# A change to a kernel

A Trainium2 kernel in raw Bass. Each change is traced through the code before it is run; then its result is given, and at the end why.

## The inputs

From the reference program:

~~~python
D_MODEL = 1024
BATCH = 1
SEQ = 512
DEPTH = 2
GRID_W = 64
CTX_LEN = 256
EPS = 1e-6
F32 = jnp.float32
HEAD_DIM = 64
GROUP_W = D_MODEL // 2
D_FF = 256 * ((8 * D_MODEL // 3 + 255) // 256)
N_MOD = 9
NA_HEADS = GROUP_W // HEAD_DIM
NA_WIN_R = 8
NA_WIN_C = 16
NA_QBLK = 16
NA_STRIP = NA_QBLK + NA_WIN_C
SSD_HEADS = GROUP_W // HEAD_DIM
SSD_P = HEAD_DIM
SSD_GROUPS = 2
SSD_STATE = 128
SSD_CONV = 4
SSD_CHUNK = 128
SSD_CONV_CH = GROUP_W + 2 * SSD_GROUPS * SSD_STATE
LRU_W = GROUP_W
LRU_BLOCKS = LRU_W // HEAD_DIM
LRU_BS = LRU_W // LRU_BLOCKS
LRU_CONV = 4
LRU_C = 8.0
DIFF_HEADS = GROUP_W // (2 * HEAD_DIM)
DIFF_QBLK = 128
ROPE_BASE = 10000.0
AB_SPLITS = (GROUP_W, GROUP_W, GROUP_W, GROUP_W, SSD_CONV_CH, 2 * SSD_HEADS)
AB_IN = sum(AB_SPLITS)
CD_SPLITS = (LRU_W, LRU_W, GROUP_W, GROUP_W, GROUP_W)
CD_IN = sum(CD_SPLITS)
kernel_name = 'hybrid_na_ssd_rglru_diffattn_prefix_dit'
~~~

The reference program's inputs, by name, type and shape:

~~~text
x: float32 [1, 512, 1024]
c: float32 [1, 1024]
ctx: float32 [1, 256, 1024]
c_ctx: float32 [1024]
w_mod: float32 [2, 1024, 9216]
b_mod: float32 [2, 9216]
norm_g: float32 [2, 3, 1024]
ffn_w1: float32 [2, 2, 1024, 2816]
ffn_w3: float32 [2, 2, 1024, 2816]
ffn_w2: float32 [2, 2, 2816, 1024]
ab_w_in: float32 [1, 1024, 3088]
ab_w_out: float32 [1, 1024, 1024]
na_q_g: float32 [1, 64]
na_k_g: float32 [1, 64]
na_rpb: float32 [1, 8, 15, 31]
ssd_conv_w: float32 [1, 4, 1024]
ssd_conv_b: float32 [1, 1024]
ssd_dt_bias: float32 [1, 2, 8]
ssd_a_log: float32 [1, 2, 8]
ssd_d: float32 [1, 8]
ssd_norm_g: float32 [1, 512]
cd_w_in: float32 [1, 1024, 2560]
cd_w_out: float32 [1, 1024, 1024]
lru_conv_w: float32 [1, 4, 512]
lru_conv_b: float32 [1, 512]
lru_wa: float32 [1, 2, 8, 64, 64]
lru_ba: float32 [1, 2, 512]
lru_wx: float32 [1, 2, 8, 64, 64]
lru_bx: float32 [1, 2, 512]
lru_lambda: float32 [1, 2, 512]
diff_q_g: float32 [1, 64]
diff_k_g: float32 [1, 64]
diff_lambda: float32 [1, 4, 64]
diff_subln_g: float32 [1, 128]
~~~

## The kernel

This version passes the check below. Parts that the changes do not touch are left out, as marked.

~~~python
from contextlib import ExitStack
import numpy as np
import concourse.bass as bass
import concourse.mybir as mybir
from concourse.alu_op_type import AluOpType as ALU
F32 = mybir.dt.float32
F32R = mybir.dt.float32r
ACT = mybir.ActivationFunctionType
AX = mybir.AxisListType
P = 128
D = 1024
NLAT, NCTX = 512, 256
T = NLAT + NCTX
KC = D // P
DFF = 2816
FC = DFF // P
FH = FC // 2
NMT = 9 * KC
# ... lines 19 to 21 left out
LT = NLAT // P
GRID_W, ROWS = 64, 8
SEGS = ((0, NLAT, 0), (NLAT, T, 1))
# ... lines 25 to 30 stand in the diff
RPB_RUN = 7 * RPB_ROW + 32 + 16
RPB_LEN = RPB_PAD + 8 * RPB_HEAD + 48
LAM_INIT = 0.8 - 0.6 * float(np.exp(-0.3))
# ... lines 34 to 36 left out
UP, DOWN = 2 * FH, KC
# ... lines 38 to 52 left out
NPAR = _c
CCOL = {n: (i * P, (i + 1) * P) for i, n in enumerate(("ident", "ones", "blk", "trif", "trib", "swap"))}
NCON = 6 * P
def build(nc, dr, upto=99):
    ctx = ExitStack()
    with ctx:
        arena0 = 2048
        def at(name, shape, word, dt=F32):
            return nc.alloc_sbuf_tensor_at(name, shape, dt, offset=arena0 + 4 * word)
        w = 0
        x = at("x", [P, KC, T], w); w += KC * T
        XH = w
# ... lines 65 to 67 left out
        H = w
# ... lines 69 to 72 left out
        raw = [at(f"raw{s}", [P, FH * P], w + s * FH * P) for s in range(2)]; w += 2 * FH * P
# ... lines 74 to 84 left out
        con = at("con", [P, NCON], w); w += NCON
        par = at("par", [P, NPAR], w); w += (NPAR + 7) // 8 * 8
        M = at("M", [P, 2 * NMT, 2], w); w += 4 * NMT
        modA = at("modA", [P, 6, KC, 2], w); w += 6 * KC * 2
        modG = at("modG", [P, 6, KC, 2], w); w += 6 * KC * 2
        sc = at("sc", [P, KC, 2], w); w += 2 * KC
        eps = at("eps", [P, 1], w); w += 8
        mcol = at("mcol", [P, 3, 2], w); w += 8
        FREE = w
        LIMIT = (229368 - arena0) // 4
        def cst(n):
# ... lines 96 to 102 stand in the diff
        kq = at("kq", [P, 8, T], w); w += 8 * T
        zs = at("zs", [P, 4, T], w); w += 4 * T
        cv = at("cv", [P, 8, T], w); w += 8 * T
        dtT = at("dtT", [16, T], H + 8 * T)
        VT0 = w
        vT = at("vT", [P, 4, T], w); w += 4 * T
        assert w <= MR + 3 * D
# ... lines 110 to 112 left out
        vsa = at("vsa", [P, 6, 512], XH + 4 * T)
# ... lines 114 to 173 left out
        G = [ctx.enter_context(nc.psum_tensor(f"G{s}", [P, 1024], F32)) for s in range(2)]
        NP = ctx.enter_context(nc.psum_tensor("NP", [P, 1024], F32))
        B67 = ctx.enter_context(nc.psum_tensor("B67", [P, 1024], F32))
# ... lines 177 to 188 stand in the diff
        scb0_landed, scb0_ready, scb_landed, scb_ready = (sem("scb0_landed"), sem("scb0_ready"), sem("scb_landed"),
                                                          sem("scb_ready"))
        sc_ready, eps_set, prep_done = sem("sc_ready"), sem("eps_set"), sem("prep_done")
        sq_done, ssq_acc, norm_sum, norm_ln, rstd_ready = (sem("sq_done"), sem("ssq_acc"), sem("norm_sum"),
                                                           sem("norm_ln"), sem("rstd_ready"))
        v_ready, aff_done, xn_hi, xn_ready = sem("v_ready"), sem("aff_done"), sem("xn_hi"), sem("xn_ready")
# ... lines 195 to 197 left out
        coef = small("coef", [P, 8, 8])
# ... lines 199 to 207 left out
        wdt_landed, wdt_hi, wdt_lo, dt_mm, dt_copied, dt_turned, dt_abs, dt_exp, dt_set, dve_chain = (
            sem(n) for n in ("wdt_landed", "wdt_hi", "wdt_lo", "dt_mm", "dt_copied", "dt_turned", "dt_abs", "dt_exp", "dt_set", "dve_chain"))
        qg_set, kq_sq, kq_sum, kq_ln, kq_rs, kq_done = (sem(n) for n in ("qg_set", "kq_sq", "kq_sum", "kq_ln", "kq_rs", "kq_done"))
# ... lines 211 to 219 stand in the diff
                             "st_mm", "hm_set", "h_set"))
        r_mm, d_ready, l_ready, e_ready, m_ready, xdt_ready, y_mm, y_read, gz_done = (
            sem(n) for n in ("r_mm", "d_ready", "l_ready", "e_ready", "m_ready", "xdt_ready", "y_mm", "y_read", "gz_done"))
        cb_set, gsq_done, gn_sum, gn_ln, gn_rs, vg_ready, gcat_hi, ssd_cat = (
# ... lines 224 to 234 stand in the diff
        SCHED = []
        for p_ in range(5):
            if p_ < 4:
# ... lines 238 to 248 left out
        NU = 40
        def strip(ap, n, width, c0):
            return ap.rearrange("p (r w) -> p r w", w=GRID_W)[:, :, c0:c0 + width]
        def vtile(g):
# ... lines 253 to 258 stand in the diff
            def load(t, slot, n, src, nk):
                if not (isinstance(t, int) and t < 2):
                    sp.wait_ge(lo_done, t - 1)
                sp.dma_start(raw[slot][:, 0:nk * P], src).then_inc(raw_landed[slot], 16)
            def load_tiles(base, count, dram, nk, row0=0):
                with sp.Fori(0, count // 2) as i:
                    for s in range(2):
                        src = dram[bass.ds(i * 2 + (row0 + s), 1)].rearrange("a p n -> (a p) n")
                        if base == 0:
                            sp.wait_ge(lo_done, i * 2 + (s + 1))
                            src = dram[bass.ds(i * 2 + (row0 + s + 2), 1)].rearrange("a p n -> (a p) n")
                            sp.dma_start(raw[s][:, 0:nk * P], src).then_inc(raw_landed[s], 16)
                        else:
                            load(i * 2 + (base + s), s, None, src, nk)
            def load_ffn(f, base):
                for h in range(2):
                    b = base + h * (UP + DOWN)
                    r = (f * 2 + h) * UP
                    if b == 0:
                        load_tiles(0, UP - 2, dr["w13"], KC, r)
# ... lines 279 to 298 stand in the diff
                load_tiles(AB, AB_IN_T, dr["abin"], KC)
                sp.wait_ge(kq_done, 8)
                for r in range(ROWS):
                    base = dr["rpb"]
                    src = bass.AP(tensor=base.tensor, offset=RPB_PAD + (7 - r) * RPB_ROW - 1,
                                  ap=[[RPB_LEN, 16], [RPB_HEAD, 8], [1, RPB_RUN]])
                    sp.dma_start(rb[16 * r:16 * r + 16, :, :], src).then_inc(rb_landed, 16)
                sp.wait_ge(cv_ready, 8)
                sp.dma_start(namask[:], dr["mask"]).then_inc(mask_landed, 16)
                load_tiles(ABO, AB_OUT_T, dr["about"], KC)
# ... lines 309 to 313 left out
            if upto >= 3:
                load_tiles(CD, 2, dr["cdin"], KC)
                sp.wait_ge(psum_free[0], CD // 2)
                sp.wait_ge(psum_free[1], CD // 2)
                sp.dma_start(rope[:], dr["rope"]).then_inc(rope_landed, 16)
                load_tiles(CD + 2, CD_IN_T - 2, dr["cdin"], KC, 2)
                sp.wait_ge(kq_done, 16)
                sp.dma_start(lruw[:].rearrange("p a n -> p (a n)"), dr["lruw"]).then_inc(lruw_landed, 16)
                load_tiles(CDO, CD_OUT_T, dr["cdout"], KC)
                load_ffn(3, BASE["ffn3"])
            for s in range(2):
                sp.wait_ge(psum_free[s], fin // 2)
            sp.dma_start(dr["out"], x[:, :, 0:NLAT] if upto >= 3 else x[:]).then_inc(out_stored, 16)
            sp.wait_ge(out_stored, 16)
        @block.tensor
        def _(pe):
# ... lines 330 to 349 left out
            def ffn(f, n, base, segs):
                for h in range(2):
# ... lines 352 to 357 left out
                    def pair(i):
                        for s in range(2):
                            gemm(i * 2 + (b + s), s, i + b // 2, KC, xh, xl, segs, xn if s == 0 else None)
# ... lines 361 to 368 left out
            def ab_in_pe():
                b = AB
                for c in range(AB_IN_T):
# ... lines 372 to 381 left out
                    if c == 10:
                        pe.wait_ge(wdt_lo, 1)
                        for k in range(KC):
                            wk = slice(16 * k, 16 * k + 16)
# ... lines 386 to 395 left out
            def na_pe():
# ... lines 397 to 399 left out
                for g in range(10):
# ... lines 401 to 405 left out
                    for c in range(4):
                        src = (vst[g % 2][:, P * c:P * c + P] if g < 8
# ... lines 408 to 477 left out
            def ssd_pe():
                pe.wait_ge(cv_ready, 8)
                for q in range(9):
# ... lines 481 to 484 left out
                    for c in range(4):
                        tt = q if q < 6 else 2 * (q - 6) + c // 2
                        src = cv[:, c if q < 6 else 4 + c % 2, P * tt:P * tt + P]
# ... lines 488 to 510 left out
                def prep_y(u):
                    tt, g, st = u // 2, u % 2, u % 2
# ... lines 513 to 530 left out
                def y(u):
                    tt, g, st = u // 2, u % 2, u % 2
# ... lines 533 to 577 left out
            def cd_in_pe():
                for c in range(CD_IN_T):
# ... lines 580 to 600 left out
                    if 0 <= i < 8:
# ... lines 602 to 606 left out
                        src = k2[:, i, 0:NLAT] if i < 4 else q2[:, i - 4, :]
                        pe.matmul((B6, B7)[i % 2], cst("swap"), src, start=True, stop=True).then_inc(rope_mm, 1)
            def cd_mid_pe():
# ... lines 610 to 637 left out
                def turn(a):
                    pe.wait_ge(w_done, a + 1)
                    if a:
                        pe.wait_ge(wt_ready, a)
                    for k in range(NT):
                        mm = pe.transpose(NP[:, P * k:P * k + P], wb[a % 2][:, P * k:P * k + P], cst("ident"))
                    mm.then_inc(tr2_done, 1)
                def values(a):
                    pe.wait_ge(wt_ready, a + 1)
# ... lines 647 to 652 left out
                    mm.then_inc(pv2_done, 1)
# ... lines 654 to 670 left out
            def cd_out_pe():
                def ready(k):
                    if k == 0:
                        pe.wait_ge(cd_cat, 4)
# ... lines 675 to 677 left out
                    gemm(CDO + c, c % 2, (CDO + c) // 2, KC, xh, xl, LSEG, ready if c == 0 else None)
            def cd_pe():
                cd_in_pe()
# ... lines 681 to 695 stand in the diff
                ab_pe()
            if upto >= 2:
                norm(2, SEGS)
# ... lines 699 to 711 left out
        def _(act):
            def split_hi(t, slot, n, nk):
                act.wait_ge(raw_landed[slot], n * 16 + 16)
                if not (isinstance(t, int) and t < 2):
                    act.wait_ge(mm_done, t - 1)
                act.activation(wh[slot][:, 0:nk * P], raw[slot][:, 0:nk * P], ACT.Copy).then_inc(hi_done, 1)
# ... lines 718 to 729 left out
            def load_scb(n):
                act.dma_start(scb[:], dr["ccb"]).then_inc(scb_landed, 16)
                act.wait_ge(scb_landed, 16 * n)
                act.activation(scb[:], scb[:], ACT.Silu).then_inc(scb_ready, 1)
            def up(b, hb, look, mods, ns):
                def pair(i, nk, mods=None, more=False):
                    split_hi(i * 2 + (b + 2), 0, i + (b // 2 + 1), nk)
                    act.wait_ge(mm_done, i * 2 + (b + 1))
                    if not (isinstance(i, int) and i == 0 and b == 0):
                        act.wait_ge(psum_free[1], i + b // 2)
                    act.activation(g1s[:, 0:ns], G[0][:, 0:ns], ACT.Silu).then_inc(psum_free[0], 1)
                    split_hi(i * 2 + (b + 3), 1, i + (b // 2 + 1), nk)
                    act.wait_ge(psum_free[1], i + (b // 2 + 1))
                    act.activation(hh[:, bass.ds(i, 1), 0:ns].rearrange("p a n -> p (a n)"), hf[:, 0:ns],
                                   ACT.Copy).then_inc(h_hi, 1)
                    if mods is not None:
                        sum_mods(i + mods)
                        if more:
                            load_mods(i + (mods + 1))
# ... lines 749 to 837 left out
            def na_act():
# ... lines 839 to 841 left out
                def expo(u):
# ... lines 843 to 845 left out
                    st = nst[:, u % 4, :]
# ... lines 847 to 860 left out
                def out_hi(gi):
                    act.wait_ge(ot_done, gi + 1)
                    src = (B6, B7)[gi % 2].rearrange("p (c t) -> p c t", c=4)
# ... lines 864 to 874 left out
            def ssd_act():
# ... lines 876 to 882 left out
                for u in range(12):
                    st = u % 2
                    act.wait_ge(d_ready, 8 * (u + 1))
                    for d in range(2):
                        act.activation(sL[st][d][:], sL[st][d][:], ACT.Exp).then_inc(l_ready, 1)
# ... lines 888 to 905 left out
            def cd_in_act():
# ... lines 907 to 914 left out
                def add_bias(i):
                    act.wait_ge(conv_done, 8 + i + 1)
                    for a, e, o in ((0, NLAT, 0), (NLAT, T, 3)):
                        ins = act.activation(xc[:, i, a:e], cb[i % 2][:, a + o:e + o], ACT.Identity,
                                             bias=pr("lcb")[:, i:i + 1])
                    ins.then_inc(cv_ready, 1)
                for c in range(CD_IN_T):
                    t, s = CD + c, c % 2
                    split_hi(t + 2, s, (t + 2) // 2, KC)
                    if c == 2:
                        act.wait_ge(coef_abs, 1)
                        act.activation(coef[:, 1, :], coef[:, 0, :], ACT.Exp, scale=-1.0).then_inc(coef_exp, 1)
                        act.wait_ge(dl_set, 2)
                        act.activation(dl[:, 2:4], dl[:, 0:2], ACT.Exp).then_inc(dl_exp, 1)
                    if 4 <= c < 7:
                        for tt in (2 * c - 8, 2 * c - 7):
                            act.wait_ge(v2_done, tt + 1)
                            act.activation(vtok[:, tt, :], (B6, B7)[tt % 2], ACT.Copy).then_inc(v2_ready, 1)
                    if 4 <= c < 12:
# ... lines 934 to 946 left out
                    if 12 <= c < 16:
# ... lines 948 to 952 left out
                        act.activation(pad[i % 2][:, 517:517 + NCTX], G[s][:, NLAT:T], ACT.Copy).then_inc(psum_free[s], 1)
# ... lines 954 to 957 left out
                    if c >= 16:
                        act.wait_ge(mm_done, t + 1)
                        act.activation(gate[:, c - 16, :], G[s][:, 0:NLAT], ACT.Gelu_apprx_tanh).then_inc(psum_free[s], 1)
            def cd_mid_act():
                act.wait_ge(coef_set, 1)
                def gates(p_):
                    for d in range(2):
                        for g, (dst, bias) in enumerate(((lR, "lba"), (lI, "lbx"))):
                            act.wait_ge(gate_mm, 4 * p_ + 2 * d + g + 1)
                            if p_:
                                act.wait_ge(lru_h, p_)
# ... lines 969 to 981 left out
                def hi(p_):
                    act.wait_ge(lru_o, p_ + 1)
                    act.activation(xh[:, p_, 0:NLAT], hsum[:, p_, :], ACT.Copy).then_inc(lru_hi, 1)
                def att(a):
                    if a < NA2:
                        for s in range(2):
                            act.wait_ge(max2_ready, 2 * a + s + 1)
                            if a >= 2:
                                act.wait_ge(w_done, a - 1)
                            act.activation(pb[a % 2][s][:], G[s][:, 0:T], ACT.Exp, bias=st2[:, a % 4, s:s + 1],
                                           accum_out=st2[:, a % 4, 2 + s:3 + s]).then_inc(p2_ready, 1)
                    if 2 <= a <= NA2 + 1:
                        act.wait_ge(tr2_done, a - 1)
                        if a >= 4:
                            act.wait_ge(pv2_done, a - 3)
                        act.activation(wtb[a % 2][:], NP[:, 0:T], ACT.Copy).then_inc(wt_ready, 1)
# ... lines 998 to 1019 left out
                for qt in range(4):
                    act.wait_ge(ov_ready, qt + 1)
                    act.activation(xh[:, 4:8, P * qt:P * qt + P], ovb[qt % 2][:].rearrange("p (h t) -> p h t", h=4), ACT.Copy
# ... lines 1023 to 1029 stand in the diff
                square(j, 0, x[:, j, :], T)
            split_hi(0, 0, 0, KC)
            split_hi(1, 1, 0, KC)
# ... lines 1033 to 1058 left out
        def _(dve):
            def split_lo(t, slot, nk):
                dve.wait_ge(hi_done, t + 1)
                dve.tensor_tensor(wl[slot][:, 0:nk * P], raw[slot][:, 0:nk * P],
                                  wh[slot][:, 0:nk * P].bitcast(F32), ALU.subtract).then_inc(lo_done, 1)
            def dot(tile, s, scv, out):
                return dve.scalar_tensor_tensor(B67[:], tile, 1.0, scv[:, s, :], ALU.mult, ALU.mult, accum_out=out)
            def dot_mods(it, mods_first):
# ... lines 1067 to 1070 left out
                for j in range(3):
                    if j or not (isinstance(it, int) and it == 0):
                        dve.wait_ge(mod_dot, it * 3 + j)
                    dot(mraw[:, j, :], 0, scb, mcol[:, j, 0:1]).then_inc(mod_dot, 1)
            def set_mods(it):
                dve.wait_ge(mod_sum, it * 3 + 3)
                c0 = it * 3 + 24
                dve.tensor_tensor(M[:, bass.ds(c0, 3), :], mcol[:],
                                  pr("bmod")[:, bass.ds(c0, 3)].unsqueeze(2).to_broadcast([P, 3, 2]),
                                  ALU.add).then_inc(mod_set, 1)
            def up(b, hb, look, mods, ns):
                def pair(i, nk):
                    split_lo(i * 2 + (b + 2), 0, nk)
                    if mods is not None and nk == KC:
                        dot_mods(i + mods, mods < 20)
                    dve.wait_ge(mm_done, i * 2 + (b + 2))
                    dve.wait_ge(psum_free[0], i + (b // 2 + 1))
                    if not (isinstance(i, int) and i == 0 and hb == 0):
                        dve.wait_ge(h_ready, i + hb)
                    dve.tensor_tensor(hf[:, 0:ns], g1s[:, 0:ns], G[1][:, 0:ns], ALU.mult).then_inc(psum_free[1], 1)
                    split_lo(i * 2 + (b + 3), 1, nk)
                    dve.wait_ge(h_hi, i + (hb + 1))
                    hs = [t_[:, bass.ds(i, 1), 0:ns].rearrange("p a n -> p (a n)") for t_ in (hl, hh)]
                    dve.tensor_tensor(hs[0], hf[:, 0:ns], hs[1].bitcast(F32), ALU.subtract).then_inc(h_ready, 1)
# ... lines 1095 to 1102 stand in the diff
                for i in range(DOWN // 2):
                    for s in range(2):
                        t = d + 2 * i + s
                        dve.wait_ge(mm_done, t + 1)
                        for a, b, c in segs:
                            j = 2 * i + s
                            ins = dve.scalar_tensor_tensor(x[:, j, a:b], G[s][:, a:b], modG[:, n, j, c:c + 1],
                                                           x[:, j, a:b], ALU.mult, ALU.add)
                        ins.then_inc(psum_free[s], 1)
                        nk = look if i == DOWN // 2 - 1 else same
                        if nk:
                            split_lo(t + 2, s, nk)
            def prep(n, it):
                dve.wait_ge(mod_set, it)
                c0 = (n // 3) * NMT + 3 * KC * (n % 3)
# ... lines 1118 to 1126 stand in the diff
                def rest(j):
                    dve.wait_ge(xn_hi, 8 * n + j + 1)
                    dve.tensor_tensor(xl[:, j, 0:ns], yn[j % 2][:, 0:ns], xh[:, j, 0:ns].bitcast(F32),
                                      ALU.subtract).then_inc(xn_ready, 1)
                for j in range(KC):
# ... lines 1132 to 1134 left out
                    for a, b, c in segs:
                        ins = dve.tensor_scalar(yn[j % 2][:, a:b], vn[j % 2][:, a:b], modA[:, n, j, c:c + 1],
                                                M[:, c0 + j, c:c + 1], ALU.mult, ALU.add)
# ... lines 1138 to 1141 left out
            def ffn(f, n, base, look, mods, segs):
                for h in range(2):
                    b = base + h * (UP + DOWN)
                    up(b, (2 * f + h) * FH, FH, None if mods is None else mods + 10 * h, segs[-1][1])
                    down(b + UP, KC if h == 0 else look, FH, n, segs)
# ... lines 1147 to 1151 left out
            def log1p_exp(e, den, s_, s2, p_):
                chain(dve.tensor_scalar(den, e, 2.0, None, ALU.add))
                chain(dve.reciprocal(den, den))
                chain(dve.tensor_tensor(s_, e, den, ALU.mult))
                chain(dve.tensor_tensor(s2, s_, s_, ALU.mult))
                chain(dve.tensor_scalar(p_, s2, 1.0 / 19, None, ALU.mult))
                for q in (17, 15, 13, 11, 9, 7, 5, 3):
# ... lines 1159 to 1165 stand in the diff
                    dve.wait_ge(kq_rs, i + 1)
                    dve.scalar_tensor_tensor(kq[:, i, :], kq[:, i, :], qg8[:, i // 4:i // 4 + 1], rstd[:],
                                             ALU.mult, ALU.mult).then_inc(kq_done, 1)
                def conv(i):
# ... lines 1170 to 1173 left out
                    src, dst = pad[i % 2], cb[i % 2]
                    for k in range(4):
                        tap = pr("scw")[:, 4 * i + k:4 * i + k + 1]
                        if k == 0:
                            ins = dve.tensor_scalar(dst[:], src[:, 0:771], tap, None, ALU.mult)
# ... lines 1179 to 1184 left out
                for c in range(AB_IN_T):
                    t, s = AB + c, c % 2
                    if c < 12:
                        dve.wait_ge(mm_done, t + 1)
                        dst = vT[:, c, :] if c < 4 else kq[:, c - 4, :]
                        if c < 8:
                            dve.tensor_copy(dst, G[s][:, 0:T]).then_inc(psum_free[s], 1)
                        else:
                            dve.tensor_copy(dst[:, 0:NLAT].rearrange("p (n r c) -> p n r c", n=4, c=16),
                                            G[s][:, 0:NLAT].rearrange("p (r n c) -> p n r c", n=4, c=16))
                            dve.tensor_copy(dst[:, NLAT:T], G[s][:, NLAT:T]).then_inc(psum_free[s], 1)
# ... lines 1196 to 1224 left out
            def na_dve():
# ... lines 1226 to 1229 left out
                for g in range(8):
                    if g >= 2:
                        dve.wait_ge(vt_done, g - 1)
# ... lines 1233 to 1235 left out
                def biased_max(u):
                    dve.wait_ge(s_done, u + 1)
                    st, bank = nst[:, u % 4, :], G[0][:, 512 * (u % 2):512 * (u % 2) + 512]
                    if u == 0:
                        dve.wait_ge(vs_ready, 10)
                    if u < 32:
                        dve.wait_ge(bm_ready, u + 1)
                        if u >= 2:
                            dve.wait_ge(p_ready, u - 1)
                        dve.tensor_tensor(nsS[u % 2][:], bank, bm[u % 2][:], ALU.add).then_inc(na_biased, 1)
                        dve.wait_ge(na_biased, u + 1)
                        dve.tensor_reduce(st[:, 0:1], nsS[u % 2][:], AX.X, ALU.max, negate=True).then_inc(nmax_ready, 1)
                    else:
                        dve.tensor_reduce(st[:, 0:2], bank.rearrange("p (w k) -> p w k", w=2), AX.X, ALU.max, negate=True
                                          ).then_inc(nmax_ready, 1)
                def scale_out(u):
# ... lines 1252 to 1259 stand in the diff
                    for w_ in range(nw):
                        o = NP[:, 512 * (u % 2) + 64 * w_:512 * (u % 2) + 64 * w_ + 64]
                        ins = dve.tensor_scalar(onorm[(u // 8 + w_) % 2][:, 64 * h:64 * h + 64], o, st[:, 4 + w_:5 + w_], None,
                                                ALU.mult)
                    ins.then_inc(o_read, 1)
                def out_lo(gi):
                    dve.wait_ge(cat_hi, gi + 1)
                    src = (B6, B7)[gi % 2].rearrange("p (c t) -> p c t", c=4)
                    if gi < 4:
                        for c in range(4):
                            ins = dve.tensor_tensor(cat_view(xl, gi)[:, c], src[:, c].rearrange("p (r w) -> p r w", w=16),
# ... lines 1271 to 1283 left out
            def ssd_dve():
# ... lines 1285 to 1309 left out
                def decays(u):
                    tt, g, st = u // 2, u % 2, u % 2
# ... lines 1312 to 1323 left out
                def weights(u):
                    tt, g, st = u // 2, u % 2, u % 2
                    v3 = lambda ap: ap.rearrange("p (h i) -> p h i", h=4)
                    dve.wait_ge(cb_set, 2 * (u + 1))
                    for d in range(2):
                        dve.wait_ge(l_ready, 2 * u + d + 1)
                        dve.tensor_tensor(v3(sL[st][d][:]), v3(sL[st][d][:]),
                                          cbm[st][d][:].unsqueeze(1).to_broadcast([P, 4, P]), ALU.mult).then_inc(m_ready, 1)
# ... lines 1332 to 1351 left out
                for c in range(5):
                    if c < 4:
# ... lines 1354 to 1356 left out
                        dve.scalar_tensor_tensor(vg[c % 2][:], gy[:, c, :], pr("ssdg")[:, c:c + 1], rsg[:], ALU.mult, ALU.mult
                                                 ).then_inc(vg_ready, 1)
                    if c >= 1:
                        dve.wait_ge(gcat_hi, c)
                        dve.tensor_tensor(xl[:, 3 + c, :], vg[(c - 1) % 2][:], xh[:, 3 + c, :].bitcast(F32), ALU.subtract
                                          ).then_inc(ssd_cat, 1)
            def cd_in_dve():
                chain(dve.tensor_scalar(coef[:, 5, :], pr("lam"), -1.0, None, ALU.mult))
                dve.tensor_tensor(coef[:, 0, :], coef[:, 5, :], pr("lam"), ALU.max).then_inc(coef_abs, 1)
                for q in range(2):
                    dve.scalar_tensor_tensor(t1b[q][:, 0:64], pr("dlam")[:, 128 * q:128 * q + 64], 1.0,
                                             pr("dlam")[:, 128 * q + 64:128 * q + 128], ALU.mult, ALU.mult,
                                             accum_out=dl[:, q:q + 1]).then_inc(dl_set, 1)
                chain(dve.tensor_scalar(qg2[:, 1:2], pr("dqg"), HD ** -0.5, None, ALU.mult))
                chain(dve.tensor_copy(qg2[:, 0:1], pr("dkg")))
                dve.tensor_scalar(dg[:, 0:1], pr("subg"), 1.0 - LAM_INIT, None, ALU.mult).then_inc(dg_set, 1)
# ... lines 1373 to 1377 left out
                def rotate(i):
                    dve.wait_ge(rope_mm, i + 1)
                    dve.wait_ge(rope_landed, 16)
# ... lines 1381 to 1386 left out
                    dve.tensor_tensor(ap, t1b[i % 2][:], t2b[:], ALU.add).then_inc(rope_done, 1)
                def conv(i):
# ... lines 1389 to 1392 left out
                    src, dst = pad[i % 2], cb[i % 2]
# ... lines 1394 to 1403 left out
                for c in range(CD_IN_T):
                    t, s = CD + c, c % 2
                    if c < 12:
                        dve.wait_ge(mm_done, t + 1)
                        if c < 8:
                            dve.tensor_copy(vT2[:, c, :] if c < 4 else k2[:, c - 4, :], G[s][:, 0:T]).then_inc(psum_free[s], 1)
# ... lines 1410 to 1432 left out
            def cd_mid_dve():
                def comp(p_):
                    for d in range(2):
# ... lines 1436 to 1438 left out
                        dve.scalar_tensor_tensor(lR[d][:], lX[d][:], 1.0, lR[d][:], ALU.add, ALU.mult).then_inc(lru_m, 1)
                def scan(p_):
                    for d in range(2):
# ... lines 1442 to 1444 left out
                        if d == 0:
# ... lines 1446 to 1448 left out
                            dve.tensor_tensor_scan(hsum[:, p_, :], A_[:, 0:NLAT], B_[:, 0:NLAT], X_[:, T - 1:T],
                                                   ALU.mult, ALU.add).then_inc(scan_l, 1)
                        else:
                            dve.tensor_tensor_scan(X_[:, T - 1:NLAT - 1:-1], A_[:, T - 1:NLAT - 1:-1],
                                                   B_[:, T - 1:NLAT - 1:-1], 0.0, ALU.mult, ALU.add).then_inc(scan_c, 1)
                            dve.wait_ge(scan_c, e + 1)
                            dve.tensor_tensor_scan(X_[:, NLAT - 1::-1], A_[:, NLAT - 1::-1], B_[:, NLAT - 1::-1],
                                                   X_[:, NLAT:NLAT + 1], ALU.mult, ALU.add).then_inc(scan_l, 1)
                    dve.wait_ge(scan_l, 2 * p_ + 2)
                    dve.tensor_tensor(hsum[:, p_, :], hsum[:, p_, :], lX[1][:, 0:NLAT], ALU.add).then_inc(lru_h, 1)
                def gated(p_):
                    dve.wait_ge(lru_h, p_ + 1)
                    dve.tensor_tensor(hsum[:, p_, :], hsum[:, p_, :], gate[:, p_, :], ALU.mult).then_inc(lru_o, 1)
                def lo(p_):
                    dve.wait_ge(lru_hi, p_ + 1)
                    dve.tensor_tensor(xl[:, p_, 0:NLAT], hsum[:, p_, :], xh[:, p_, 0:NLAT].bitcast(F32), ALU.subtract
                                      ).then_inc(cd_cat, 1)
                def att(a):
                    if a >= 4:
                        b = a - 4
                        dve.wait_ge(pv2_done, b + 1)
                        dve.tensor_scalar(onq[b // 4][:, P * (b % 4):P * (b % 4) + P], (B6, B7)[b % 2][:, 0:P],
                                          st2[:, b % 4, 4:5], None, ALU.mult).then_inc(on_done, 1)
                    if a < NA2:
                        for s in range(2):
                            dve.wait_ge(s2_done, 2 * a + s + 1)
                            dve.tensor_reduce(st2[:, a % 4, s:s + 1], G[s][:, 0:T], AX.X, ALU.max, negate=True
                                              ).then_inc(max2_ready, 1)
                    if 1 <= a <= NA2:
                        b = a - 1
                        st = st2[:, b % 4, :]
# ... lines 1480 to 1490 stand in the diff
                                                 ).then_inc(w_done, 1)
                dve.wait_ge(dlam_set, 1)
# ... lines 1493 to 1503 left out
                dve.wait_ge(dg_set, 1)
# ... lines 1505 to 1508 left out
                for qt in range(5):
# ... lines 1510 to 1514 left out
                    if qt:
                        q = qt - 1
                        dve.wait_ge(oq_hi, qt)
# ... lines 1518 to 1542 stand in the diff
            if upto >= 1:
                prep(1, 20)
                norm(1, SEGS)
# ... lines 1546 to 1566 left out
        def _(pool):
# ... lines 1568 to 1589 left out
            def ab_pool():
# ... lines 1591 to 1593 left out
                for u in range(32):
                    n, h = u // 8, u % 8
                    if u >= 2:
                        pool.wait_ge(na_biased, u - 1)
# ... lines 1598 to 1615 left out
                for u in range(12):
                    tt, g, st = u // 2, u % 2, u % 2
# ... lines 1618 to 1621 left out
                    for d in range(2):
                        pool.tensor_tensor(xdt[st][d][:].rearrange("p (h q) -> p h q", q=64),
# ... lines 1624 to 1627 left out
                        gate(tt - 1)
                gate(5)
            def cd_pool():
                pool.wait_ge(rope_landed, 16)
                for i in range(8):
                    pool.wait_ge(kq_done, 8 + i + 1)
                    pool.wait_ge(dl_set, 2)
                    if i >= 2:
                        pool.wait_ge(rope_done, i - 1)
                    src = k2[:, i, 0:NLAT] if i < 4 else q2[:, i - 4, :]
                    pool.tensor_tensor(t1b[i % 2][:], src, rope[:, 0, :], ALU.mult).then_inc(t1_ready, 1)
                for p_ in range(4):
                    for d in range(2):
# ... lines 1641 to 1664 left out
def host_arrays(a):
    f = np.float32
    def tiles(w_, cols=None):
        k, n = w_.shape
        return np.ascontiguousarray(w_.reshape(k // P, P, n // P, P).transpose(2, 1, 0, 3)).reshape(n // P, P, k)
    def vec(v):
        return np.asarray(v).reshape(-1, P).T
    out = {}
# ... lines 1673 to 1680 stand in the diff
        for h in range(2):
            t1, t3 = tiles(a["ffn_w1"][i, h]), tiles(a["ffn_w3"][i, h])
            w13.append(np.stack([t1, t3], 1).reshape(2 * FC, P, D))
            for q in range(2):
                w2.append(tiles(a["ffn_w2"][i, h][q * FH * P:(q + 1) * FH * P]))
    out["w13"], out["w2"] = np.concatenate(w13), np.concatenate(w2)
    abw, gw = a["ab_w_in"][0], 512
    order = [(2 * gw, 3 * gw), (gw, 2 * gw), (0, gw), (4 * gw, 6 * gw), (3 * gw, 4 * gw)]
    out["abin"] = np.concatenate([tiles(abw[:, p:q]) for p, q in order])
    out["wdt"] = np.ascontiguousarray(abw[:, 6 * gw:].reshape(KC, P, 16).transpose(1, 0, 2)).reshape(P, KC * 16)
    out["about"] = tiles(a["ab_w_out"][0])
# ... lines 1692 to 1707 left out
    par = {
# ... lines 1709 to 1725 left out
    con = {"ident": np.eye(P, dtype=f), "ones": np.ones((P, P), f),
# ... lines 1727 to 1732 left out
    pair = (i % 64) // 2
# ... lines 1734 to 1743 left out
def kernel(**inputs):
# ... lines 1745 to 1748 left out
    dr = {k: nc.dram_tensor("in_" + k, v.shape, F32, kind="ExternalInput").ap() for k, v in arrays.items()}
    dr["out"] = nc.dram_tensor("out_t", (P, KC, NLAT), F32, kind="ExternalOutput").ap()
# ... lines 1751 to 1754 left out
~~~

## The check

Each version is built for the chip and then run in the instruction-level simulator with its race detector on. The run must end, and the outputs must be finite and agree with the reference within bounds. A version can fail by a data race, a semaphore race, a deadlock, NaN or inf, wrong values, a read of memory that it has not written, or a refusal by the build. The simulator fills memory that was never written with NaN and refuses most reads of bytes that still belong to an earlier tile.

## Change 1, to the kernel above

~~~diff
--- before.py
+++ after.py
@@ -25,6 +25,9 @@
 LSEG = ((0, NLAT, 0),)
 STRIP0 = (0, 8, 24, 32)
 STRIP_OFF = (0, 8, 8, 16)
+PE_MINI = (1, 3, 5, 7, 9, 11, 13)
+DVE_MINI = (0, 2, 4, 6, 8, 10, 12, 14, 15)
+MINI_GROUPS = ((0, 1, 2), (3, 4, 5, 6), (7, 8, 9, 10), (11, 12, 13), (14, 15))
 RPB_PAD = 32
 RPB_ROW = 31
 RPB_HEAD = 15 * 31
@@ -96,7 +99,8 @@
             return con[:, CCOL[n][0]:CCOL[n][1]]
         def pr(n):
             return par[:, PCOL[n][0]:PCOL[n][1]]
-        mini = [at(f"mini{s}", [P, 4, D], H + s * 4 * D) for s in range(4)]
+        mini = [at(f"mini{j}", [P, D], XH + j * D) for j in range(2 * KC)]
+        gmini = [at(f"gmini{s}", [P, 4, D], H + 4 * D + s * 8 * D) for s in range(2)]
         scb0 = at("scb0", [P, 2, D], MR)
         scb = at("scb", [P, 2, D], SQ)
         w = H
@@ -177,12 +181,13 @@
         B6, B7 = B67[:, 0:512], B67[:, 512:1024]
         def sem(name):
             return ctx.enter_context(nc.semaphore(name))
-        con_landed, x_landed, out_stored = sem("con_landed"), sem("x_landed"), sem("out_stored")
+        par_landed, con_landed, x_landed, out_stored = sem("par_landed"), sem("con_landed"), sem("x_landed"), sem("out_stored")
         raw_landed = [sem("raw_landed0"), sem("raw_landed1")]
         hi_done, lo_done, mm_done = sem("hi_done"), sem("lo_done"), sem("mm_done")
         psum_free = [sem("psum_free0"), sem("psum_free1")]
         h_hi, h_ready = sem("h_hi"), sem("h_ready")
-        mini_landed = [sem(f"mini_landed{s}") for s in range(4)]
+        mini_landed = [sem(f"mini_landed{q}") for q in range(len(MINI_GROUPS))]
+        gate_prep = sem("gate_prep")
         mini_mm, mini_dot, mini_set = sem("mini_mm"), sem("mini_dot"), sem("mini_set")
         mod_landed, mod_dot, mod_prod, mod_sum, mod_set = (sem("mod_landed"), sem("mod_dot"), sem("mod_prod"),
                                                            sem("mod_sum"), sem("mod_set"))
@@ -211,9 +216,9 @@
         pad_zero, conv_tap, conv_done, cv_ready = (sem(n) for n in ("pad_zero", "conv_tap", "conv_done", "cv_ready"))
         rb_landed, mask_landed, bm_zero, bm_ready = (sem(n) for n in ("rb_landed", "mask_landed", "bm_zero", "bm_ready"))
         vst_ready = sem("vst_ready")
-        vt_done, vs_ready, s_done, na_biased, nmax_ready, p_ready, tr_done, pt_ready, pv_done, rinv_ready, o_read = (
+        vt_done, vs_ready, s_done, na_biased, nmax_ready, p_ready, tr_done, pt_ready, pv_done, inv_ready, o_read = (
             sem(n) for n in ("vt_done", "vs_ready", "s_done", "na_biased", "nmax_ready", "p_ready", "tr_done", "pt_ready",
-                             "pv_done", "rinv_ready", "o_read"))
+                             "pv_done", "inv_ready", "o_read"))
         ot_done, cat_hi, na_cat = sem("ot_done"), sem("cat_hi"), sem("na_cat")
         tk_done, tk_ready, acs_mm, acs_set, tm_set, dend_set, dw_set, xw_ready, st_mm, hm_set, h_set = (
             sem(n) for n in ("tk_done", "tk_ready", "acs_mm", "acs_set", "tm_set", "dend_set", "dw_set", "xw_ready",
@@ -224,11 +229,11 @@
             sem(n) for n in ("cb_set", "gsq_done", "gn_sum", "gn_ln", "gn_rs", "vg_ready", "gcat_hi", "ssd_cat"))
         names = ("rope_landed lruw_landed coef_abs coef_exp coef_set dl_set dl_exp dlam_set dg_set v2_done v2_ready rope_mm "
                  "t1_ready t2_set rope_done gate_mm gate_sig lru_a lru_t lru_a2 lru_m lru_ix lru_q lru_b scan_c scan_l "
-                 "lru_h lru_o lru_hi cd_cat s2_done max2_ready p2_ready rinv2 w_done tr2_done wt_ready pv2_done "
+                 "lru_h lru_o lru_hi cd_cat s2_done max2_ready p2_ready w_done tr2_done wt_ready pv2_done "
                  "ss_ready ss_ln rr_ready onr_done on_done oq_done ov_ready oq_hi cd_cat2")
         (rope_landed, lruw_landed, coef_abs, coef_exp, coef_set, dl_set, dl_exp, dlam_set, dg_set, v2_done, v2_ready, rope_mm,
          t1_ready, t2_set, rope_done, gate_mm, gate_sig, lru_a, lru_t, lru_a2, lru_m, lru_ix, lru_q, lru_b, scan_c, scan_l,
-         lru_h, lru_o, lru_hi, cd_cat, s2_done, max2_ready, p2_ready, rinv2, w_done, tr2_done, wt_ready, pv2_done,
+         lru_h, lru_o, lru_hi, cd_cat, s2_done, max2_ready, p2_ready, w_done, tr2_done, wt_ready, pv2_done,
          ss_ready, ss_ln, rr_ready, onr_done, on_done, oq_done, ov_ready, oq_hi, cd_cat2) = (sem(n) for n in names.split())
         CD, CDO = BASE["cd_in"], BASE["cd_out"]
         NA2 = 16
@@ -253,6 +258,8 @@
             return vsa[:, g, :] if g < 6 else vsb[:, g - 6, :]
         def heads(col, n, width):
             return col.unsqueeze(2).to_broadcast([P, n, width])
+        def group(j):
+            return [j in g for g in MINI_GROUPS].index(True)
         block = ctx.enter_context(nc.Block())
         @block.sync
         def _(sp):
@@ -279,20 +286,20 @@
                     else:
                         load_tiles(b, UP, dr["w13"], KC, r)
                     load_tiles(b + UP, DOWN, dr["w2"], FH, (f * 2 + h) * DOWN)
-            sp.dma_start(par[:], dr["par"]).then_inc(con_landed, 16)
-            sp.dma_start(con[:], dr["con"]).then_inc(con_landed, 16)
+            sp.dma_start(par[:], dr["par"]).then_inc(par_landed, 16)
             sp.dma_start(scb0[:], dr["ccb"]).then_inc(scb0_landed, 16)
             sp.dma_start(x[:], dr["x"]).then_inc(x_landed, 16)
+            for j in range(2 * KC):
+                src = dr["wmk"][PE_MINI.index(j)] if j in PE_MINI else dr["wmn"][j]
+                sp.dma_start(mini[j][:], src).then_inc(mini_landed[group(j)], 16)
+                if j == KC:
+                    sp.dma_start(con[:], dr["con"]).then_inc(con_landed, 16)
+                if j in (10, 12):
+                    s = j // 2 - 5
+                    sp.dma_start(raw[s][:, 0:D], dr["w13"][s]).then_inc(raw_landed[s], 16)
+            for s in range(2):
+                sp.dma_start(gmini[s][:], dr["wmn"][16 + 4 * s:20 + 4 * s].rearrange("t p n -> p t n")).then_inc(mini_landed[0], 16)
             sp.dma_start(wdt[:], dr["wdt"]).then_inc(wdt_landed, 16)
-            for s in range(2):
-                sp.dma_start(raw[s][:, 0:D], dr["w13"][s]).then_inc(raw_landed[s], 16)
-            for b in range(6):
-                if b == 4:
-                    sp.wait_ge(mini_mm, 1)
-                if b == 5:
-                    sp.wait_ge(mini_dot, 8)
-                src = dr["wmk"][2 * b:2 * b + 4] if b % 2 == 0 else dr["wmn"][4 * b:4 * b + 4]
-                sp.dma_start(mini[b % 4][:], src.rearrange("t p n -> p t n")).then_inc(mini_landed[b % 4], 16)
             load_ffn(0, BASE["ffn0"])
             fin = BASE["ffn0"] + FFN_T
             if upto >= 1:
@@ -681,15 +688,13 @@
                 cd_mid_pe()
                 cd_out_pe()
             pe.wait_ge(sc_ready, 1)
-            for b in (0, 2, 4):
-                pe.wait_ge(mini_landed[b % 4], 16 * (b // 4 + 1))
-                for j in range(4):
-                    for k in range(KC):
-                        c0 = 2 * (4 * b + j)
-                        mm = pe.matmul(G[0][:, c0:c0 + 2], mini[b % 4][:, j, k * P:(k + 1) * P], sc[:, k, :],
-                                       start=(k == 0), stop=(k == KC - 1))
-                mm.then_inc(mini_mm, 1)
-            pe.wait_ge(con_landed, 32)
+            for j in PE_MINI:
+                pe.wait_ge(mini_landed[group(j)], 16 * len(MINI_GROUPS[group(j)]))
+                for k in range(KC):
+                    mm = pe.matmul(G[0][:, 2 * j:2 * j + 2], mini[j][:, k * P:(k + 1) * P], sc[:, k, :],
+                                   start=(k == 0), stop=(k == KC - 1))
+            mm.then_inc(mini_mm, 1)
+            pe.wait_ge(con_landed, 16)
             norm(0, SEGS)
             ffn(0, 0, BASE["ffn0"], SEGS)
             if upto >= 1:
@@ -1023,7 +1028,7 @@
                                    ).then_inc(oq_hi, 1)
             act.wait_ge(scb0_landed, 16)
             act.activation(scb0[:], scb0[:], ACT.Silu).then_inc(scb0_ready, 1)
-            act.wait_ge(con_landed, 32)
+            act.wait_ge(par_landed, 16)
             act.activation(sc[:].rearrange("p k s -> p (k s)"), pr("cc"), ACT.Silu).then_inc(sc_ready, 1)
             act.wait_ge(x_landed, 16)
             for j in range(KC):
@@ -1095,8 +1100,10 @@
                     if mods is not None and nk == KC:
                         set_mods(i + mods)
                 if b == 0:
-                    pair(0, KC)
-                with dve.Fori(int(b == 0), FH - 1) as i:
+                    for i in range(4):
+                        pair(i, KC)
+                        gate_dots(i)
+                with dve.Fori(4 * (b == 0), FH - 1) as i:
                     pair(i, KC)
                 pair(FH - 1, look)
             def down(d, look, same, n, segs):
@@ -1118,9 +1125,30 @@
                 g = pr("normg")[:, 8 * n:8 * n + 8].unsqueeze(2).to_broadcast([P, KC, 2])
                 dve.scalar_tensor_tensor(modA[:, n], M[:, c0 + KC:c0 + 2 * KC, :], 1.0, g, ALU.add, ALU.mult
                                          ).then_inc(prep_done, 1)
+                if n:
+                    gate_of(n)
+                    dve.wait_ge(gate_prep, n + 1)
+                dve.wait_ge(prep_done, n + 1)
+            def gate_of(n):
+                c0 = (n // 3) * NMT + 3 * KC * (n % 3)
                 dve.tensor_scalar(modG[:, n], M[:, c0 + 2 * KC:c0 + 3 * KC, :], 1.0 if n % 3 == 1 else 0.5, None,
-                                  ALU.mult).then_inc(prep_done, 1)
-                dve.wait_ge(prep_done, 2 * (n + 1))
+                                  ALU.mult).then_inc(gate_prep, 1)
+            def gate_dots(i):
+                n0 = 2 * len(DVE_MINI)
+                if i == 0:
+                    dve.wait_ge(mini_landed[0], 16 * (len(MINI_GROUPS[0]) + 2))
+                dve.wait_ge(mod_dot, 3 * (i + 1))
+                for q in (2 * i, 2 * i + 1):
+                    for s in range(2):
+                        dve.wait_ge(mini_dot, n0 + 2 * q + s)
+                        dot(gmini[q // 4][:, q % 4, :], s, scb, M[:, 16 + q, s:s + 1]).then_inc(mini_dot, 1)
+                dve.wait_ge(mini_dot, n0 + 4 * i + 4)
+                if i == 3:
+                    dve.tensor_tensor(M[:, 16:24, :], M[:, 16:24, :], pr("bmod")[:, 16:24].unsqueeze(2).to_broadcast([P, KC, 2]),
+                                      ALU.add).then_inc(mini_set, 1)
+                    dve.wait_ge(mini_set, 4)
+                    gate_of(0)
+                    dve.wait_ge(gate_prep, 1)
             def norm(n, segs):
                 ns = segs[-1][1]
                 c0 = (n // 3) * NMT + 3 * KC * (n % 3)
@@ -1159,7 +1187,7 @@
                     chain(dve.scalar_tensor_tensor(p_, p_, 1.0 / q, s2, ALU.add, ALU.mult))
                 chain(dve.scalar_tensor_tensor(p_, p_, 1.0, s_, ALU.add, ALU.mult))
             def ab_in_dve():
-                dve.wait_ge(con_landed, 32)
+                dve.wait_ge(con_landed, 16)
                 dve.tensor_scalar(qg8[:, 1:2], pr("naqg"), HD ** -0.5, None, ALU.mult).then_inc(qg_set, 1)
                 dve.tensor_copy(qg8[:, 0:1], pr("nakg")).then_inc(qg_set, 1)
                 def kq_norm(i):
@@ -1252,8 +1280,8 @@
                     h, st = u % 8, nst[:, u % 4, :]
                     nw = 1 if u < 32 else 2
                     dve.wait_ge(p_ready, u + 1)
-                    dve.reciprocal(st[:, 4:4 + nw], st[:, 2:2 + nw]).then_inc(rinv_ready, 1)
-                    dve.wait_ge(rinv_ready, u + 1)
+                    dve.reciprocal(st[:, 4:4 + nw], st[:, 2:2 + nw]).then_inc(inv_ready, 1)
+                    dve.wait_ge(inv_ready, u + 1)
                     dve.wait_ge(pv_done, u + 1)
                     if h == 0 and u // 8 >= 2:
                         dve.wait_ge(ot_done, min(u // 8 - 1, 4) if u < 32 else 4)
@@ -1480,11 +1508,11 @@
                         dve.wait_ge(p2_ready, 2 * b + 2)
                         if b >= 4:
                             dve.wait_ge(on_done, b - 3)
-                        dve.reciprocal(st[:, 4:6], st[:, 2:4]).then_inc(rinv2, 1)
-                        dve.wait_ge(rinv2, 2 * b + 1)
+                        dve.reciprocal(st[:, 4:6], st[:, 2:4]).then_inc(inv_ready, 1)
+                        dve.wait_ge(inv_ready, NU + 2 * b + 1)
                         dve.scalar_tensor_tensor(st[:, 6:7], st[:, 5:6], dl[:, 5:6], st[:, 2:3], ALU.mult, ALU.mult
-                                                 ).then_inc(rinv2, 1)
-                        dve.wait_ge(rinv2, 2 * b + 2)
+                                                 ).then_inc(inv_ready, 1)
+                        dve.wait_ge(inv_ready, NU + 2 * b + 2)
                         if b >= 2:
                             dve.wait_ge(tr2_done, b - 1)
                         dve.scalar_tensor_tensor(wb[b % 2][:], pb[b % 2][1][:], st[:, 6:7], pb[b % 2][0][:], ALU.mult, ALU.add
@@ -1518,25 +1546,24 @@
                         dve.tensor_tensor(xl[:, 4:8, P * q:P * q + P], ovb[q % 2][:].rearrange("p (h t) -> p h t", h=4),
                                           xh[:, 4:8, P * q:P * q + P].bitcast(F32), ALU.subtract).then_inc(cd_cat2, 1)
             dve.memset(eps[:], EPS).then_inc(eps_set, 1)
-            dve.wait_ge(con_landed, 32)
-            split_lo(0, 0, KC)
-            split_lo(1, 1, KC)
             dve.wait_ge(scb0_ready, 1)
-            for q, b in enumerate((1, 3, 5)):
-                dve.wait_ge(mini_landed[b % 4], 16 * (b // 4 + 1))
-                for j in range(4):
-                    for s in range(2):
-                        if q + j + s:
-                            dve.wait_ge(mini_dot, 8 * q + 2 * j + s)
-                        dot(mini[b % 4][:, j, :], s, scb0, M[:, 4 * b + j, s:s + 1]).then_inc(mini_dot, 1)
-            dve.wait_ge(mini_mm, 3)
-            dve.wait_ge(mini_dot, 24)
-            for b in range(6):
-                src = M[:, 4 * b:4 * b + 4, :] if b % 2 else G[0][:, 8 * b:8 * b + 8].rearrange("p (t s) -> p t s", s=2)
-                dve.tensor_tensor(M[:, 4 * b:4 * b + 4, :], src,
-                                  pr("bmod")[:, 4 * b:4 * b + 4].unsqueeze(2).to_broadcast([P, 4, 2]), ALU.add
+            for q, j in enumerate(DVE_MINI):
+                dve.wait_ge(mini_landed[group(j)], 16 * len(MINI_GROUPS[group(j)]))
+                for s in range(2):
+                    if q + s:
+                        dve.wait_ge(mini_dot, 2 * q + s)
+                    dot(mini[j][:], s, scb0, M[:, j, s:s + 1]).then_inc(mini_dot, 1)
+                if q in (6, 7):
+                    split_lo(q - 6, q - 6, KC)
+            dve.wait_ge(par_landed, 16)
+            dve.wait_ge(mini_mm, 1)
+            dve.wait_ge(mini_dot, 2 * len(DVE_MINI))
+            pairs = G[0][:, 0:4 * KC].rearrange("p (t s) -> p t s", s=2)
+            for js, src in ((slice(1, 14, 2), pairs), (slice(0, 15, 2), M), (slice(15, 16), M)):
+                n_ = len(range(16)[js])
+                dve.tensor_tensor(M[:, js, :], src[:, js, :], pr("bmod")[:, js].unsqueeze(2).to_broadcast([P, n_, 2]), ALU.add
                                   ).then_inc(mini_set, 1)
-            dve.wait_ge(mini_set, 6)
+            dve.wait_ge(mini_set, 3)
             prep(0, 0)
             norm(0, SEGS)
             ffn(0, 0, BASE["ffn0"], KC if upto >= 1 else 0, 0, SEGS)
@@ -1673,8 +1700,7 @@
     xt = np.concatenate([a["x"][0], a["ctx"][0]], axis=0).T
     out["x"] = np.ascontiguousarray(xt.reshape(KC, P, T).transpose(1, 0, 2))
     out["wmn"] = np.stack([a["w_mod"][i].T.reshape(NMT, P, D) for i in range(2)]).reshape(2 * NMT, P, D)
-    wk = tiles(a["w_mod"][0][:, 0:24 * P]).reshape(6, 4, P, D)
-    out["wmk"] = wk[0::2].reshape(12, P, D)
+    out["wmk"] = tiles(a["w_mod"][0][:, 0:16 * P])[list(PE_MINI)]
     out["ccb"] = np.broadcast_to(np.stack([a["c"][0], a["c_ctx"]])[None], (P, 2, D))
     w13, w2 = [], []
     for i in range(2):
~~~

### Trace

1. Hunks in order.
   - Constants: `PE_MINI` (7 tiles), `DVE_MINI` (9 tiles), `MINI_GROUPS` (3, 4, 4, 3 and 2 tiles).
   - Buffers: 16 `mini` tiles at `XH + j*D`, and two `gmini` tiles at `H + 4D` and `H + 12D`.
   - Semaphores: `par_landed` splits from `con_landed`; `mini_landed` goes from 4 to 5; `gate_prep` is new; `rinv_ready` and `rinv2` become one `inv_ready`; `group(j)` picks the group.
   - SP: par, scb0, x, 16 minis with con and the two raw tiles between them, then the two gminis on `mini_landed[0]`, then wdt.
   - PE: 7 tiles into `G[0]`, one `mini_mm`.
   - ACT: the wait is now on `par_landed`.
   - DVE: `up` peels 4 pairs with `gate_dots`; `prep` leaves the gate to `gate_of`; the prologue uses 9 tiles and three bias adds.
   - Host: `wmk` becomes 7 tiles.

2. Index cover. Odd tiles 1 to 13 are on PE, the even ones 0 to 14 and 15 on DVE: 16 in all. `tiles(...)[list(PE_MINI)]` is (7, P, D), and `dr["wmk"][PE_MINI.index(j)]` is [P, D], matching `mini[j]`. The bias slices cover 7 + 8 + 1 = 16 columns, from `pairs` for odd 1..13 and from `M` for the others. Columns 16..23 come from `wmn[16:24]`. The values are consistent.

3. SBUF overlap of the gate tiles. The lines giving H and `hh`/`hl` are left out, so the exact distances are not printed. If `xh` and `xl` are two [8, 768] tiles from XH, H is XH + 12288; the minis then end at H + 4096, exactly where `gmini[0]` begins. If `hh` and `hl` are adjacent [11, 768] tiles from H, pair 5 is the first to touch both gmini tiles (`hh` 3840..4608, `hl` 12288..13056). ACT writes `hh` of pair 5 only after `psum_free[1]` of DVE's pair 5, which follows `gate_dots(3)` and its waits. On that layout no overwrite occurs.

4. Minis against norm 0. DVE passes `wait_ge(mini_mm, 1)` and `wait_ge(mini_dot, 18)` before prep and norm, so both PE's and DVE's reads precede its `vn`/`yn` work, and `xh` is derived from that work. PE's single `mini_mm` sits on the last matmul; matmuls complete in program order according to the Trainium skill's TensorE page, so it covers all seven tiles.

5. PSUM. Each tile's group uses columns 2j, 2j+1 of `G[0]` and finishes before the next starts, so a later `start=True` clears bits of finished groups only. DVE reads `G[0]` after `mini_mm`. The dots write `B67`; in `gate_dots` the wait `mod_dot >= 3*(i+1)` orders the first gate dot after `dot_mods(i)`, and `mini_dot >= n0+4*i+4` orders the next pair's dots after it.

6. Counts on DVE. `n0 = 18`. For i=0, the four dots wait 18, 19, 20, 21 and the end waits 22. For i=2, they wait 26..29, then 30. For i=3, the last wait is 34. `mini_set` goes 3, then 4. `gate_prep` is 1 after `gate_of(0)`, and `prep(1)` waits 2. `prep_done` is one per prep. A waiter on `prep_done` in left-out lines cannot be judged. The Fori begins at 4 for b == 0 and 0 otherwise, so every pair runs once.

7. `inv_ready`: 40 increments from `scale_out` (NU = 40), then waits 41, 42, ... from the 16 attention trips, all incremented and waited on DVE in sequence. No ambiguity there.

8. Could the moved `split_lo` deadlock? It waits `hi_done` 1 and 2. ACT's split needs its squares and raw tiles, the latter issued by SP after minis 10 and 12 with no SP wait in front. Before the change DVE also waited on `hi_done`, and before its dots, so ACT reached that point without them. No cycle shows in the printed lines.

9. `con_landed` now has one DMA and waits of 16 on PE and in `ab_in_dve`; `par_landed` likewise has one DMA, waited on ACT before `pr("cc")` and on DVE before `pr("bmod")`. In `prep`, `pr("normg")` follows the latter.

10. Landing semaphores by group. Group 1: four DMAs, waits of 64. Groups 2, 3 and 4: 64, 48 and 32, each the full total of its DMAs. A partial count is never used there.

11. Group 0: three mini DMAs give 48. DVE waits `mini_landed[0]` at `16 * len(MINI_GROUPS[0])` = 48 for tiles 0 and 2, and PE waits 48 for tile 1. But SP also issues two gmini DMAs with `.then_inc(mini_landed[0], 16)`, total 80. Does anything order those increments after the 48 waits?

12. The SP program between mini 2 and gmini 0 has only `dma_start` calls: minis 3..15, con and two raw tiles. No `sp.wait_ge` stands there; the old waits on `mini_mm` and `mini_dot` were removed with the old loop. So all five DMAs on this semaphore can be in flight together, and neither DVE's nor PE's wait need have passed when a gmini increment arrives.

13. Does the queue order save it? The Trainium skill's DMA page says an HWDGE copy's 16 is a sum of increments by independent engines (or the sequencer's immediate share), that completion is not FIFO per issuing engine, and that two in-flight DMAs sharing one semaphore can fill an earlier one's count. Example: twelve engines have posted for all five DMAs (60), while four have yet to land mini 2 and posted only two each (8): the value is 68, above 48, with part of mini 2 not landed. The wait at 48 can be met by gmini increments. Tile 0 or 1 could be the late one equally.

14. Does the later wait `16 * (len(MINI_GROUPS[0]) + 2)` = 80 repair it? It is a full total and guards the gminis properly, but it comes in `gate_dots(0)`, long after tiles 0, 1 and 2 were read under 48. The defect stays with the earlier waits.

15. Weighing. Layout, counters and PSUM use close on the printed lines or on the stated layout. The open fault is `mini_landed[0]`: a wait for 48 of 80 with unordered increments from other DMAs. It sits at the first mini wait on DVE and PE, earlier than any other doubtful place, and the lack of ordering exists on every schedule, although actual stale data needs unlucky timing. The same gap could be reported as a data race on `mini[0..2]`, but the semaphore is the direct object. The forecast is a semaphore race on `mini_landed[0]`.

Verdict before the run: it fails with a semaphore race (chance of passing: 17 in 100).

### Result

The version failed with a semaphore race.

~~~text
SemaphoreRace: DVE (I-9595) waits for semaphore $113 mini_landed0 >= 48, which can be met by SP (I-217) (incremented it to 16), SP (I-218) (incremented it to 32), SP (I-219) (incremented it to 48) and also by SP (I-219) (incremented it to 48), SP (I-236) (incremented it to 64), SP (I-237) (incremented it to 80): on hardware the wait may pass after either.
~~~

## Trying a fix

Steps 11 to 13 found it. I-217, I-218 and I-219 are minis 0 to 2, making 48; I-236 and I-237 are the `gmini` DMAs, making 80. A wait on SP for the first 48 orders the later increments after those counted, with no additional semaphore.

~~~diff
--- before.py
+++ after.py
@@ -298,4 +298,5 @@
                     s = j // 2 - 5
                     sp.dma_start(raw[s][:, 0:D], dr["w13"][s]).then_inc(raw_landed[s], 16)
+            sp.wait_ge(mini_landed[0], 16 * len(MINI_GROUPS[0]))
             for s in range(2):
                 sp.dma_start(gmini[s][:], dr["wmn"][16 + 4 * s:20 + 4 * s].rearrange("t p n -> p t n")).then_inc(mini_landed[0], 16)
~~~

Both gate DMAs are issued only after minis 0 to 2 have posted all 48, so the waits for 48 on DVE and PE cannot count them; 80 remains the full total. SP waits only for DMAs already issued, so no cycle arises. The remaining risk is a fault hidden behind the first one, such as an overlap of `gmini` with buffers in left-out lines or a miscounted wait there. Chance of passing: 82 in 100.

The patched version passed the check.

The run confirms that an SP wait for the first 48 closes the race and that no second fault stops the check; the patched version was not run on a chip. It cures the fault, since the gate increments now come after those that the waits count. It gives up some overlap: the `gmini` and `wdt` loads are issued only once minis 0 to 2 have landed.

## Why change 1 failed

The rule that decides the case is in the Trainium skill's DMA page: only the full count of all DMAs in flight on a semaphore means that their data has landed. An increment that a wait does not count is safe when it is ordered after the wait, or after the increments that the wait counted.

In the passing kernel the second use of a slot's semaphore was issued only after `sp.wait_ge(mini_mm, 1)` or `sp.wait_ge(mini_dot, 8)`, which follow the waits for 16. A chip could read stale mini tiles, since that page observed such reads on trn2; this kernel was not run there.

The trace in hindsight. The forecast was right, and by the right cause: steps 11 to 13 decided it, with step 12 finding no `sp.wait_ge` between mini 2 and the gminis. Step 14 rightly kept the wait at 80 from counting as a repair. The message names only DVE's wait; PE's equal wait follows from the code. Step 3's layout rests on left-out lines and an assumed distance, and step 6 left other `prep_done` waiters open. The patched version, which leaves both as they were, passes, so neither makes the check fail.

To carry over. When DMAs are added to a semaphore that already has a wait, sum all increments that can be in flight and require that each wait equals that full sum, or that the extra DMAs are issued only after the wait has passed or after the increments that it counts have arrived.
